# Hybrid attention step: RMS norm, input projection, two attention branches, output projection

A Trainium2 kernel in Tile, and a series of changes to it. Each change is traced through the code, then its result is given.

The kernel normalises nine token tiles, transposes them on TensorE and splits each value into a high and a low float32r part. The input projection accumulates products of those parts in PSUM, first directly for the slices in `NB`, then as seven block products per weight pair, then unit by unit. Keys, values and gates pass through DRAM to two attention branches, and a final blocked product with `w_out` adds the residual and stores `y_p` and `y_s`. In `wpool`, weight splits rotate through the tags `wraw`, `whi` and `wlo`, each with two slots. The framework derives every semaphore from recorded reads and writes, and a slot passes on only when all accessors of its earlier tile are done.

## The kernel

This version passes the check below. Parts that the changes do not touch are left out, as marked.

~~~python
from contextlib import ExitStack
import concourse.bass as bass
import concourse.tile as tile
from concourse import mybir
from concourse._compat import with_exitstack
from concourse.masks import make_identity
F32 = mybir.dt.float32
F32R = mybir.dt.float32r
AF = mybir.ActivationFunctionType
OP = mybir.AluOpType
AX = mybir.AxisListType
PS = bass.MemoryType.PSUM
DR = bass.MemoryType.DRAM
D = 1024
KT = 8
NP = 1024
NS = 64
T = NP + NS
NT = 9
PAST = 512
NPAIR = 4
EPS = 1e-6
BIG = 1e30
CH = [(0, 384), (384, 768), (768, 1088)]
HF = T // 2
XC = [(0, 256), (256, HF)]
@with_exitstack
def hybrid_step_kernel(ctx: ExitStack, tc: tile.TileContext, x_prompt, x_sample, c_sbk, c_sbv, c_cbk, c_cbv,
                       norm_w, w_in, q_norm_w, k_norm_w, rel_bias, w_proj_sb, w_proj_cb, w_out,
                       y_p, y_s, o_sbk_p, o_sbv_p, o_cbk_p, o_cbv_p, o_sbk_s, o_sbv_s, o_cbk_s, o_cbv_s):
    nc = tc.nc
    V, A, G, TE, SP = nc.vector, nc.scalar, nc.gpsimd, nc.tensor, nc.sync
# ... lines 33 to 37 left out
    o_sbk_p, o_sbv_p, o_cbk_p, o_cbv_p, o_sbk_s, o_sbv_s, o_cbk_s, o_cbv_s = (
        a[0, 0].rearrange("t h d -> t (h d)")
        for a in (o_sbk_p, o_sbv_p, o_cbk_p, o_cbv_p, o_sbk_s, o_sbv_s, o_cbk_s, o_cbv_s))
    y_p, y_s = y_p[0], y_s[0]
    def rdma(out, in_):
        out, in_ = (a if isinstance(a, bass.AP) else a[:] for a in (out, in_))
        SP.dma_start(out.bitcast(F32), in_.bitcast(F32))
    def rows(t):
        return 128 if t < 8 else NS
    def tok(prompt, sample, t):
        return prompt[t * 128:(t + 1) * 128] if t < 8 else sample[:, :]
    def xc(t):
        return t * 128 if t < 4 else HF + (t - 4) * 128
    def pieces(a, b):
        out = []
        for c0, c1, n0 in ((0, 512, 0), (512, HF, NP), (HF, HF + 512, 512), (HF + 512, T, NP + 32)):
            x, y = max(a, c0), min(b, c1)
            if x < y:
                out.append((x - a, n0 + x - c0, y - x))
        return out
    dram = ctx.enter_context(tc.tile_pool(name="dram", bufs=1, space=DR))
    d_sbv = dram.tile([T, 512], F32, name="d_sbv")
    d_dv = dram.tile([T + PAST, 512], F32, name="d_dv")
    d_cbv = dram.tile([T, 512], F32, name="d_cbv")
    d_qT = {b: [dram.tile([128, 2, T], F32R, name=f"d_q{b}T{p}") for p in range(NPAIR)] for b in ("sb", "cb")}
    d_kT = {b: [dram.tile([128, 2, T], F32R, name=f"d_k{b}T{p}") for p in range(NPAIR)] for b in ("sb", "cb")}
    d_cT = {b: [dram.tile([128, 2, PAST], F32R, name=f"d_c{b}T{p}") for p in range(NPAIR)] for b in ("sb", "cb")}
    d_z = {b: [dram.tile([128, T], F32, name=f"d_z{b}{p}") for p in range(NPAIR)] for b in ("sb", "cb")}
    d_g = {b: [dram.tile([128, T], F32, name=f"d_g{b}{u}") for u in range(KT)] for b in ("sb", "cb")}
    d_o = {b: [[dram.tile([128, w], F32, name=f"d_o{b}{p}{h}") for h, w in enumerate((768, T - 768))]
               for p in range(NPAIR)] for b in ("sb", "cb")}
    d_rb = [dram.tile([128, 768], F32, name=f"d_rb{h}") for h in range(8)]
    consts = ctx.enter_context(tc.tile_pool(name="consts", bufs=1))
    def pad(pool, n):
        pool.tile([128, n // 4], F32, name=f"pad{n}", bufs=1)
    pad(consts, 96)
    ident = consts.tile([128, 128], F32, name="ident")
    make_identity(nc, ident)
    pad(consts, 64)
    wpool = ctx.enter_context(tc.tile_pool(name="wp", bufs=2))
    class Weights:
        def __init__(self):
            self.src, self.raw, self.sp = {}, {}, {}
        def load(self, key, pool, src, shape, extra="", nx=1):
            raw = pool.tile(shape, F32, name="wraw" + extra, bufs=nx if extra else 2)
            SP.dma_start(raw, src)
            self.raw[key] = (raw, pool, shape, extra)
        def hi(self, key):
            raw, pool, shape, extra = self.raw[key]
            h = pool.tile(shape, F32R, name="whi" + extra, bufs=2)
            A.activation(h, raw, AF.Copy)
            self.sp[key] = (h, None)
        def lo(self, key, eng=None):
            raw, pool, shape, extra = self.raw.pop(key)
            h = self.sp[key][0]
            l = pool.tile(shape, F32R, name="wlo" + extra, bufs=2)
            (eng or G).tensor_tensor(out=l, in0=raw, in1=h[:].bitcast(F32), op=OP.subtract)
            self.sp[key] = (h, l)
        def split(self, key, eng=None):
            self.hi(key)
            self.lo(key, eng)
    W = Weights()
    def load_unit(j):
        c = units[j][1]
        W.load(("u", j), wpool, w_in[:, c:c + 128].rearrange("(k p) n -> p k n", p=128), [128, KT, 128])
    xpool = ctx.enter_context(tc.tile_pool(name="xn", bufs=1, side="right"))
    x0 = xpool.tile([128, 4, T], F32R, name="xa")
    xm = xpool.tile([128, 2, 4, T], F32R, name="xm")
    x3 = xpool.tile([128, 4, T], F32R, name="xb")
    xhl = [[x0[:], xm[:, 0]], [xm[:, 1], x3[:]]]
    def xk(s, k):
        return xhl[s][k // 4][:, k % 4]
# ... lines 110 to 115 left out
    pairs += [("copy", 5120 + 128 * j, d_g["cb"][j:j + 2]) for j in range(0, 4, 2)]
    units = [("ev_act", 5120 + 128 * j, (AF.Copy, d_g["cb"][j])) for j in range(4, KT)]
    def put_t(dst, src):
        A.activation(dst[0], src, AF.Copy)
        V.tensor_tensor(out=dst[1], in0=src, in1=dst[0].bitcast(F32), op=OP.subtract)
    def make_t(tm, pool):
        x = lambda s, h, k, c: xhl[s][h][:, k, c * HF:(c + 1) * HF].bitcast(F32)
        def put(n, k, src):
            put_t([tm[n][s][:, k] for s in range(2)], src)
        def sub(a, b, k):
            d = pool.tile([128, HF], F32, name="d")
            V.tensor_tensor(out=d, in0=x(0, *a[:1], k, a[1]), in1=x(0, *b[:1], k, b[1]), op=OP.subtract)
            V.tensor_tensor(out=d, in0=d, in1=x(1, *a[:1], k, a[1]), op=OP.add)
            V.tensor_tensor(out=d, in0=d, in1=x(1, *b[:1], k, b[1]), op=OP.subtract)
            return d
        def less(h, c, d, k):
            e = pool.tile([128, HF], F32, name="d")
            V.tensor_tensor(out=e, in0=x(0, h, k, c), in1=d, op=OP.subtract)
            V.tensor_tensor(out=e, in0=e, in1=x(1, h, k, c), op=OP.add)
            return e
        def sums_of(k):
            d = sub((0, 1), (0, 0), k)
            yield 0, k, d
            d = less(1, 1, d, k)
            yield 1, k, d
            yield 3, k, less(1, 0, d, k)
            yield 2, k, sub((1, 1), (0, 1), k)
# ... lines 143 to 150 left out
    psF = ctx.enter_context(tc.tile_pool(name="af", bufs=2, space=PS))
    with ExitStack() as ph:
        sx = ExitStack()
        natx = sx.enter_context(tc.tile_pool(name="natx", bufs=2))
        pn = ph.enter_context(tc.tile_pool(name="pn", bufs=2, side="right"))
        p1x = ExitStack()
        p1 = p1x.enter_context(tc.tile_pool(name="p1", bufs=2))
        psA = ph.enter_context(tc.tile_pool(name="p1acc", bufs=1, space=PS))
        psT = ph.enter_context(tc.tile_pool(name="p1tr", bufs=2, space=PS))
        psK = ph.enter_context(tc.tile_pool(name="p1k", bufs=1, space=PS))
        TO = [8] + list(range(8))
        NB = [1024, 2560, 2816, 2048, 2304, 1280, 3072, 3328]
        nb = len(NB)
        xts, xns, hl, cks = {}, {}, {}, {}
        def load_x(t):
            xt = p1.tile([128, D], F32, name="xt", bufs=4)
            SP.dma_start(xt[:rows(t)], tok(x_prompt, x_sample, t))
            xts[t] = xt
        def load_nat(i, h):
            W.load((i, h), wpool if h == 0 else natx,
                   w_in[h * 512:(h + 1) * 512, NB[i]:NB[i] + 256].rearrange("(k p) n -> p k n", p=128),
                   [128, 4, 256], "" if h == 0 else "x")
        load_x(8)
        nw8 = pn.tile([8, 128], F32, name="nw8", bufs=1)
# ... lines 175 to 180 left out
        half = pn.tile([128, 8], F32, name="half", bufs=1)
        G.memset(half, -0.5)
        wqk = pn.tile([128, 2, 64], F32, name="wqk", bufs=1)
        rbs = {}
        def load_rb():
            rbs[0] = p1.tile([128, 8, 257], F32, name="ck", bufs=1)
            SP.dma_start(rbs[0], rel_bias[0:1].to_broadcast([128, 8, 257]))
        def make_rb(h):
            rb = rbs[0]
            rx = p1.tile([128, 768], F32, name="rx", bufs=3)
            V.tensor_scalar(rx[:, 0:512], rb[:, h, 256:257].to_broadcast([128, 512]), -1.0, None, op0=OP.mult)
            V.tensor_scalar(rx[:, 512:768], rb[:, h, 255::-1], -1.0, None, op0=OP.mult)
            SP.dma_start(d_rb[h], rx)
        def rsqrt(dst, src, scale, n):
            G.tensor_scalar(dst, src, scale, EPS, op0=OP.mult, op1=OP.add)
            G.tensor_tensor(out=dst, in0=dst, in1=half[:src.shape[0], :n], op=OP.pow)
        rst = {}
        def prep_s(t):
            r = rows(t)
            sq = p1.tile([128, D], F32, name="sq", bufs=1)
            ms = p1.tile([128, 1], F32, name="ms", bufs=4)
            rst[t] = p1.tile([128, 1], F32, name="rs", bufs=4)
            A.activation(sq[:r], xts[t][:r], AF.Square, accum_out=ms[:r])
            rsqrt(rst[t][:r], ms[:r], 1.0 / D, 1)
        def prep_a(t):
            r = rows(t)
            xt = xts.pop(t)
            xn = p1.tile([128, D], F32, name="xn", bufs=2)
            for c in (slice(0, 512), slice(512, D)):
                V.scalar_tensor_tensor(xn[:r, c], xt[:r, c], rst[t][:r], nw[:r, c], op0=OP.mult, op1=OP.mult)
            xns[t] = xn
        xs = pn.tile([128, KT, 128], F32R, name="xs", bufs=1)
        def prep_b(t):
            r = rows(t)
            xn = xns.pop(t)
            for hf in range(2):
                pt = psT.tile([128, 4, 128], F32, name="pt")
                for k in range(4):
                    TE.transpose(pt[:, k, :r], xn[:r, (hf * 4 + k) * 128:(hf * 4 + k + 1) * 128], ident[:r, :r])
                if t == 8:
                    s = xs[:, hf * 4:hf * 4 + 4]
                    A.activation(s[:, :, 0:64], pt[:, :, :r], AF.Copy)
                    V.tensor_tensor(out=s[:, :, 64:128], in0=pt[:, :, :r], in1=s[:, :, 0:64].bitcast(F32),
                                    op=OP.subtract)
                    continue
                h, l = (xhl[s][hf][:, :, xc(t):xc(t) + r] for s in range(2))
                A.activation(h, pt[:, :, :r], AF.Copy)
                V.tensor_tensor(out=l, in0=pt[:, :, :r], in1=h.bitcast(F32), op=OP.subtract)
        def fold(pool, ps):
            n = ps.shape[-1]
            lo = pool.tile([64, 256], F32, name="fl", bufs=1)
            A.activation(lo[:, :n], ps[64:128], AF.Copy)
            V.tensor_tensor(out=lo[:, :n], in0=ps[0:64], in1=lo[:, :n], op=OP.add)
            return lo
        def evac_nat(i, t, ps):
            r = rows(t)
            if t == 8:
                ps = fold(pn, ps)
            c0 = NB[i]
            grp = c0 // 512
            n0 = c0 % 512
            if grp in (2, 6):
                v = pn.tile([128, 256], F32, name="vst", bufs=3)
                A.activation(v[:r], ps[:r, :], AF.Copy)
# ... lines 245 to 253 left out
            sq = p1.tile([128, 256], F32, name="sqn")
            ms = p1.tile([128, 4], F32, name="msn")
            rs = p1.tile([128, 4], F32, name="rsn", bufs=3)
            qn = p1.tile([128, 4, 64], F32, name="qn", bufs=5)
            A.activation(qn[:r].rearrange("p h d -> p (h d)"), ps[:r, :], AF.Copy)
            A.activation(sq[:r], ps[:r, :], AF.Square)
            V.tensor_reduce(ms[:r], sq[:r].rearrange("p (h d) -> p h d", d=64), axis=AX.X, op=OP.add)
            rsqrt(rs[:r], ms[:r], 1.0 / 64, 4)
            return qn, rs
        def norm_nat(i, t, qn, rs):
            r = rows(t)
            n0 = NB[i] % 512
            isk = 1 if NB[i] // 512 == 5 else 0
            V.tensor_tensor(out=qn[:r], in0=qn[:r], in1=rs[:r, :, None].to_broadcast([r, 4, 64]), op=OP.mult)
            V.tensor_tensor(out=qn[:r], in0=qn[:r], in1=wqk[:r, None, isk, :].to_broadcast([r, 4, 64]),
                            op=OP.mult)
            if isk:
                if t == 8:
# ... lines 272 to 275 left out
        def post_nat(i, t, qn):
# ... lines 277 to 280 left out
            if t in (8, 4):
                hl[0] = p1.tile([128, 2, 2, 576], F32R, name="hl", bufs=3)
            h = hl[0]
            pt = psK.tile([128, 2, 128], F32, name="pk")
# ... lines 285 to 287 left out
            c = 512 if t == 8 else (t % 4) * 128
            o = slice(c, c + r)
            A.activation(h[:, :, 0, o], pt[:, :, :r], AF.Copy)
            V.tensor_tensor(out=h[:, :, 1, o], in0=pt[:, :, :r], in1=h[:, :, 0, o].bitcast(F32), op=OP.subtract)
            dst = (d_kT if isk else d_qT)["cb"]
# ... lines 293 to 297 left out
        def cache_load(b):
            src = c_sbk if b == "sb" else c_cbk
            ck = p1.tile([128, 4, 512], F32, name="ck", bufs=1)
            SP.dma_start(ck, src.rearrange("(t p) c -> p t c", p=128))
            cks[b] = ck
        def cache_pair(b, p):
            pt = psK.tile([128, 4, 128], F32, name="pc")
            for t in range(4):
                TE.transpose(pt[:, t], cks[b][:, t, p * 128:(p + 1) * 128], ident)
            h = p1.tile([128, 2, 512], F32R, name="hc", bufs=1)
            A.activation(h[:, 0], pt[:].rearrange("p t c -> p (t c)"), AF.Copy)
            V.tensor_tensor(out=h[:, 1], in0=pt[:].rearrange("p t c -> p (t c)"), in1=h[:, 0].bitcast(F32),
                            op=OP.subtract)
            rdma(d_cT[b][p], h)
        raws, blk, sums = {}, {}, {}
        def load_raw(n):
# ... lines 314 to 320 left out
            raws[n] = (natx if own else wpool).tile([128, 4, 256], F32, name="wrawx" if own else "wraw",
                                                    bufs=1 if own else 2)
            SP.dma_start(raws[n], w_in[h * 512:(h + 1) * 512, c:c + 256].rearrange("(k p) n -> p k n", p=128))
        def presum(n):
            i, s = divmod(n, 7)
            if i >= len(pairs) or s not in (1, 4, 6):
                return
            a, b = slice(0, 128), slice(128, 256)
            r1, r2 = raws[2 * i], raws[2 * i + 1]
            def total(x, y, op):
                d = ws.tile([128, 4, 128], F32, name="ws")
                V.tensor_tensor(out=d, in0=x, in1=y, op=op)
                return d[:]
            if s == 1:
                sums[1] = total(r1[:, :, b], r2[:, :, b], OP.add)
                sums[2] = total(sums[1], r1[:, :, a], OP.subtract)
            elif s == 4:
# ... lines 338 to 341 left out
        def prep(n):
            i, s = divmod(n, 7)
            if i >= len(pairs):
                return
            a, b = slice(0, 128), slice(128, 256)
            r1, r2 = raws[2 * i], raws[2 * i + 1] if s else None
            if s == 0:
# ... lines 349 to 353 left out
            else:
                src = sums[{1: 2, 2: 1, 4: 3, 6: 4}[s]]
            shape = [128, 2, 4, 128]
            if s in (2, 3, 4):
                t = natx.tile(shape, F32R, name="wlox" if s == 3 else "whix", bufs=2)
            else:
                t = wpool.tile(shape, F32R, name="whi" if s in (0, 5) else "wlo", bufs=2)
            A.activation(t[:, 0], src, AF.Copy)
            G.tensor_tensor(out=t[:, 1], in0=src, in1=t[:, 0].bitcast(F32), op=OP.subtract)
            blk[n] = t
# ... lines 364 to 366 left out
        idle = psK.tile([128, 4, 128], F32, name="pc")
        def beat(n):
            for k in range(n):
                TE.matmul(idle[:, k % 4], ident, ident, start=True, stop=True)
        beat(4)
        nwt = pn.tile([128, 8], F32, name="nwt", bufs=1)
        spread = [psF.tile([128, 512], F32, name="acc") for c in range(2)]
# ... lines 374 to 376 left out
        nw = p1.tile([128, D], F32, name="nw", bufs=1)
        for c in range(2):
            for k in range(4):
                TE.transpose(spread[c][:, k * 128:(k + 1) * 128],
                             nwt[:, 4 * c + k:4 * c + k + 1].to_broadcast([128, 128]), ident)
            V.tensor_copy(nw[:, c * 512:(c + 1) * 512], spread[c])
        beat(5)
        prep_s(8)
        prep_a(8)
        prep_s(0)
        prep_b(8)
        beat(3)
        prep_a(0)
        W.hi((0, 0))
        W.hi((0, 1))
        W.lo((0, 0), V)
        W.lo((0, 1), V)
        load_x(4)
        pend, raw1 = [], None
        def ready(j):
            if 2 < j < 7:
                prep_a(j + 1)
            prep_b(j)
            if j == 0:
                prep_s(1)
            if j < 3:
                prep_a(j + 1)
            if j + 2 < 8:
                prep_s(j + 2)
            if j + 5 < 8:
                load_x(j + 5)
        def product(ps, t, ns, k, n, first, last):
            w = W.sp[i, k // 4][n // (ns - 1)][:, k % 4]
            x = xs[:, k] if t == 8 else xk(n % 2, k)[:, xc(t):xc(t) + rows(t)]
            TE.matmul(ps, x, w, start=first, stop=last)
        for i in range(nb):
            for ti, t in enumerate(TO):
                r = rows(t)
                last = (i, ti) >= (nb - 1, NT - 3)
                ps = (psA if ti % 3 == 2 and not last else psF).tile([128, 512], F32, name="acc")[:, :256]
                ns = 2 if t == 8 else 3
                steps = [(k, n) for k in range(KT) for n in range(ns)]
                if i == 0:
                    steps.sort(key=lambda e: (e[1], e[0]))
                    if ti == 0:
                        part8, steps = steps[12:], steps[:12]
                for m, (k, n) in enumerate(steps):
                    if i == 0 and m == (4, 20, 18, 14, 10, 6, 2, 0, -1)[ti]:
                        ready(ti)
                    if i == 0 and ti == 1 and m == 8:
                        for m8, e in enumerate(part8):
                            product(ps8, 8, 2, *e, False, m8 == 3)
                    product(ps, t, ns, k, n, m == 0, ti + i > 0 and m == len(steps) - 1)
                if i == 0 and ti == 0:
                    ps8 = ps
                    continue
                if i == 0 and ti == 1:
                    evac_nat(0, 8, ps8)
                if len(pend) >= 3 or (pend and pend[0][0] < i and ti > 3):
                    post_nat(*pend.pop(0))
                got = evac_nat(i, t, ps)
                if raw1:
# ... lines 439 to 459 left out
                if i >= 5 and p1x is not None and not pend and not raw1 and ti >= 3:
                    p1x.close()
                    p1x = None
                    tp = sx.enter_context(tc.tile_pool(name="tp", bufs=1))
                    pad(tp, 64)
                    tms = [[tp.tile([128, 4, HF], F32R, name=f"t{n}{s}") for s in "hl"] for n in range(4)]
                    ws = sx.enter_context(tc.tile_pool(name="ws", bufs=3))
                    tq = ph.enter_context(tc.tile_pool(name="tq", bufs=3))
# ... lines 468 to 497 left out
    with ExitStack() as ph:
        up = ph.enter_context(tc.tile_pool(name="a2u", bufs=3, side="right"))
        psB = ph.enter_context(tc.tile_pool(name="a2p", bufs=1, space=PS))
        LEAD, HB = 5, 4
        later = []
        def soon(n, f):
            later.append([n, f])
        def step():
            for e in later[:]:
                e[0] -= 1
                if e[0] < 0:
                    later.remove(e)
                    e[1]()
        def stores(pair, half, c, src, dst):
            a, b = XC[c]
            for o, n0, n in pieces(half * HF + a, half * HF + b):
                pair(dst[..., n0:n0 + n], src[..., o:o + n])
        def emit(i, w, half, c, src, ps):
# ... lines 516 to 518 left out
            if kind in ("sig", "silu", "copy"):
                sg = up.tile([128, 2, 288], F32R, name="hl", bufs=HB)[:, 0].bitcast(F32)
# ... lines 521 to 525 left out
            h = up.tile([128, 2, 288], F32R, name="hl", bufs=HB)
# ... lines 527 to 534 left out
            if ps:
                kf = up.tile([128, 288], F32, name="kf", bufs=2)
                V.tensor_copy(kf[:, :n], src[:, :n])
            def out():
                pt = psF.tile([128, 512], F32, name="acc")
                ko = up.tile([128, 2, 128], F32, name="ko", bufs=4)
# ... lines 541 to 543 left out
                if c == 1:
                    TE.transpose(pt[:32, 256:384], kf[:, 256:288], ident)
                    kos = up.tile([32, 128], F32, name="kos", bufs=2)
# ... lines 547 to 553 left out
        def dv_load(r0, rows_, cur, prev, c):
            a, b = (up.tile([128, 256], F32, name=x, bufs=3) for x in ("dva", "dvb"))
# ... lines 556 to 565 left out
        def dv_sub():
            r0, r, c, a, b = dvs.pop(0)
            G.tensor_tensor(out=a[:r], in0=a[:r], in1=b[:r], op=OP.subtract)
            soon(0, lambda: SP.dma_start(d_dv[r0:r0 + r, c], a[:r]))
# ... lines 570 to 576 left out
        def dv_step(load):
            if load and dv_jobs:
                dv_load(*dv_jobs.pop(0))
            elif not load and (len(dvs) > 1 or dvs and not dv_jobs):
                dv_sub()
# ... lines 582 to 589 left out
        BANK = "1231223"
        for i in range(len(pairs)):
            bank, s1, u2, u3 = {}, {}, {}, {}
            for s in range(7):
# ... lines 594 to 604 left out
                for c, (a, b) in enumerate(XC):
                    m = b - a
                    if s < 3:
                        bank[BANK[s], c] = psB.tile([128, 512], F32, name=f"b{BANK[s]}{c}")
# ... lines 609 to 613 left out
                    if s == 0:
                        s1[c] = up.tile([128, 288], F32, name="s1")
                        A.activation(s1[c][:, :m], ps[:, :m], AF.Copy)
                    elif s in (1, 4):
                        u = up.tile([128, 288], F32, name="u2" if s == 1 else "u3")
# ... lines 619 to 637 left out
    ak = att.enter_context(tc.tile_pool(name="ak", bufs=2))
    pad(ak, 64)
    am = att.enter_context(tc.tile_pool(name="am", bufs=2))
    pad(am, 64)
    psZ = att.enter_context(tc.tile_pool(name="az", bufs=3, space=PS))
    psT = att.enter_context(tc.tile_pool(name="at", bufs=2, space=PS))
    psO = att.enter_context(tc.tile_pool(name="ao", bufs=1, space=PS))
    ab = att.enter_context(tc.tile_pool(name="ab", bufs=1))
    sbx = ExitStack()
    ax = sbx.enter_context(tc.tile_pool(name="axs", bufs=2))
    imp = ax.tile([128, NP], F32, name="imp", bufs=1)
    G.memset(imp[:, 0:896], 0.0)
    V.tensor_tensor_scan(imp[:, 896:1024], ident, ident, 0.0, op0=OP.max, op1=OP.max)
    ims = ax.tile([128, 576], F32, name="ims", bufs=1)
# ... lines 652 to 654 left out
    vl = ax.tile([128, NPAIR, 16], F32, name="vl", bufs=1)
    vrow = ax.tile([16, 512], F32, name="vrow", bufs=1)
    def load_vl():
        SP.dma_start(vrow[0:8], d_sbv[0:NP].rearrange("(t q) c -> t q c", q=128)[:, 127])
        SP.dma_start(vrow[8:9], d_sbv[T - 1:T])
    def make_vl():
        pt = psT.tile([128, 4, 128], F32, name="pt")
        for p in range(NPAIR):
            TE.transpose(pt[:, p, 0:9], vrow[0:9, p * 128:(p + 1) * 128], ident[0:9, 0:9])
        V.tensor_copy(vl[:, :, 0:9], pt[:, :, 0:9])
    deferred = []
    def flush(every=False):
        todo = deferred[:]
        deferred.clear()
        for n, f in todo:
            if n <= 0 or every:
                f()
            else:
                deferred.append((n - 1, f))
    def store_later(dst, src, n=0):
        deferred.append((0, lambda: G.dma_start(dst, src)))
    def place_k(dst, src, o0, o1, a, b):
        for hd in range(2):
            for m in range(2):
                rdma(dst[m * 64:m * 64 + 64, hd, a:b], src[hd * 64:hd * 64 + 64, m, o0:o1])
    def place_q(dst, src, o0, o1):
        for hd in range(2):
            h = slice(64 * hd, 64 * hd + 64)
            if o0 == NP:
                rdma(dst[h, :, h], src[h, :, o0:o1])
                continue
            for dup in range(2):
                rdma(dst[dup * 64:dup * 64 + 64, 2 * hd:2 * hd + 2, 0:o1 - o0], src[h, :, o0:o1])
    SQ, KS, VP, BI, st, wT, zts = {}, {}, {}, {}, {}, {}, {}
    sqs = am.tile([128, 2, 128], F32R, name="sqs", bufs=1)
    G.memset(sqs[:].bitcast(F32), 0.0)
    def alloc_q(key, ci):
        if ci == 3:
            SQ[key, 3] = sqs
        else:
            n = min(CH[ci][1], NP) - CH[ci][0]
            SQ[key, ci] = am.tile([128, 4, n], F32R, name=f"sq{ci}", bufs=2 if ci == 2 else 1)
        return SQ[key, ci]
    def alloc_k(key, s):
        if s:
            KS[key, 1] = ak.tile([128, 2, 576], F32R, name="kss", bufs=1)
        else:
            KS[key, 0] = ak.tile([128, 2, NP], F32R, name="ks", bufs=2)
        return KS[key, s]
    def load_v(b, p):
        src, cache, n0 = (d_dv, d_dv[NP:NP + PAST], NP + PAST) if b == "sb" else (d_cbv, c_cbv, NP)
        c = slice(p * 128, (p + 1) * 128)
        vp = am.tile([128, 8, 128], F32, name="vp", bufs=2)
        vs = am.tile([128, 5, 128], F32, name="vs", bufs=1)
        SP.dma_start(vp, src[0:NP, c].rearrange("(t q) c -> q t c", q=128))
        SP.dma_start(vs[:, 0:4], cache[:, c].rearrange("(t q) c -> q t c", q=128))
        SP.dma_start(vs[0:64, 4], src[n0:n0 + NS, c])
        VP[b, p] = (vp, vs)
    def load_q(b, p, ci):
        x, y = CH[ci] if ci < 3 else (NP, T)
        if ci < 3:
            y = min(y, NP)
        place_q(alloc_q((b, p), ci), d_qT[b][p][:], x, y)
    def load_k(b, p, s):
        if s:
            ks = alloc_k((b, p), 1)
            rdma(ks[:, :, 0:512], d_cT[b][p])
            rdma(ks[:, :, 512:576], d_kT[b][p][:, :, NP:T])
        else:
            place_k(alloc_k((b, p), 0), d_kT[b][p][:], 0, NP, 0, NP)
    def ev_act(func, dst, ci, a, b, ps):
        n = b - a
        sg = am.tile([128, 384], F32, name="sg", bufs=3)
        A.activation(sg[:, :n], ps[:, :n], func)
        for o, n0, m in pieces(a, b):
            store_later(dst[:, n0:n0 + m], sg[:, o:o + m])
    KIND = {"ev_act": ev_act}
    late = {}
    ogq = []
    tick, when = [0], {}
    def og_step(now, force=False):
        if now:
            tick[0] += 1
# ... lines 738 to 747 left out
    def run_fill():
        for j, (kind, c, args) in enumerate(units):
            wh, wl = W.sp.pop(("u", j))
            for ci, (a, b) in enumerate(CH):
                ps = psF.tile([128, 512], F32, name="acc")
                for k in range(KT):
                    for n, (w, x) in enumerate(((wh, 0), (wh, 1), (wl, 0))):
                        TE.matmul(ps[:, :b - a], w[:, k], xk(x, k)[:, a:b], start=k == 0 and n == 0,
                                  stop=k == KT - 1 and n == 2)
                        if ci == k == n == 0 and j + 1 == len(units):
                            load_og("sb", 0, late["y"])
                            late["tbx"] = ExitStack()
                            late["tbp"] = late["tbx"].enter_context(tc.tile_pool(name="tbp", bufs=1, side="right"))
# ... lines 761 to 776 left out
        late["tbt"] = xpool.tile([128, KT, T], F32, name="xm")
# ... lines 778 to 781 left out
    def og(b, s, p):
        return xhl[s][s][:, p] if b == "sb" else late["og"][s][:, p]
    def tb(u):
        return late["tbt"][:, u]
    def load_proj(i):
        if i < 8:
# ... lines 788 to 792 left out
            raw = wpool.tile([128, 4, 256], F32, name="wraw")
# ... lines 794 to 798 left out
    def load_og(b, ci, stage, ps=range(NPAIR)):
        a, e = CH[ci]
        for p in ps:
            if b == "sb":
                ots[ci, p] = stage.tile([128, 384], F32, name="ot", bufs=4)
            elif p % 2 == 0:
                t = stage.tile([128, 2, 384], F32, name="ot", bufs=2)
                ots[ci, p], ots[ci, p + 1] = t[:, 0], t[:, 1]
            SP.dma_start(ots[ci, p][:, :e - a], d_o[b][p][ci // 2][:, a - 768 * (ci // 2):e - 768 * (ci // 2)])
            when[b, ci, p] = tick[0]
    def og_hi(b, ci, p):
        a, e = CH[ci]
        A.activation(og(b, 0, p)[:, a:e], ots[ci, p][:, :e - a], AF.Copy)
    def og_lo(b, ci, p):
        a, e = CH[ci]
        ot = ots.pop((ci, p))
        (V if p % 2 and (b, ci) not in (("cb", 0), ("cb", 1)) else G).tensor_tensor(out=og(b, 1, p)[:, a:e], in0=ot[:, :e - a],
                                          in1=og(b, 0, p)[:, a:e].bitcast(F32), op=OP.subtract)
    def make_og(b, ci):
        for p in range(NPAIR):
            og_hi(b, ci, p)
            og_lo(b, ci, p)
    gts = {}
    def load_gate(pool, name, key, us, ci):
        a, e = CH[ci]
        gts[key] = pool.tile([128, 2, 384], F32, name=name, bufs=2)
        for w, d in enumerate(us):
            SP.dma_start(gts[key][:, w, :e - a], d[:, a:e])
    def proj_sb(pool):
# ... lines 828 to 831 left out
        for j, (i, ci) in enumerate(order):
# ... lines 833 to 839 left out
            for uu in range(2):
                cw = slice(uu * 128, uu * 128 + 128)
                ps = psF.tile([128, 512], F32, name="acc")
# ... lines 843 to 855 left out
    def load_gcb(j):
        if j < 12:
            i, ci = divmod(j, 3)
            load_gate(*((late["tbp"], "gt") if j % 4 < 2 else (late["y"], "ot")), ("cb", j),
                      (d_g["cb"][i], d_g["cb"][i + 4]), ci)
    def sig(j):
        if j < 12:
            a, e = CH[j % 3]
            t = gts["cb", j][:, :, :e - a]
            A.activation(t, t, AF.Sigmoid)
    def proj_cb(j):
# ... lines 867 to 878 left out
        if ci:
            ps = late["psB"].tile([128, 2, 512], F32, name=f"b{ci + 1}")
            pp = [ps[:, uu] for uu in range(2)]
        else:
            pp = [late["psA"].tile([128, 512], F32, name=f"b1{uu}") for uu in range(2)]
# ... lines 884 to 895 left out
    def kept(u, a, e):
        hh, hl = late["h"][u // 4]
        return hh[:, u % 4, a:e], hl[:, u % 4, a:e], tb(u)[:, a:e]
    def keep_hi(j):
        i, ci = divmod(j, 3)
        a, e = CH[ci]
        for u, z in ((i, 512), (i + 4, NP)):
            if a < min(e, z):
                hh, _, f = kept(u, a, min(e, z))
                A.activation(hh, f, AF.Copy)
    def keep_lo(j):
        i, ci = divmod(j, 3)
        a, e = CH[ci]
        for u, z in ((i, 512), (i + 4, NP)):
            if a < min(e, z):
                hh, hl, f = kept(u, a, min(e, z))
                G.tensor_tensor(out=hl, in0=f, in1=hh.bitcast(F32), op=OP.subtract)
    def sums_h(k):
        f, tk = late["tbt"], late["tk"][k]
        x = lambda h, c: f[:, k + 4 * h, 512 * c:512 * c + 512]
        d = [psF.tile([128, 512], F32, name="acc")[:] for _ in range(2)]
        def high(n):
            for j in range(2):
                A.activation(tk[:, 0, n + j], d[j], AF.Copy)
        def low(n):
            for j in range(2):
                V.tensor_tensor(out=tk[:, 1, n + j], in0=d[j], in1=tk[:, 0, n + j].bitcast(F32), op=OP.subtract)
# ... lines 923 to 950 left out
    def band(b, t):
        if t == 8:
            return 0, 576
        if b == "sb":
            return 0, (t + 1) * 128
        k0 = max(0, t - 4)
        return k0, (t + 1 - k0) * 128
    def qk(i):
# ... lines 959 to 963 left out
        be = am.tile([128, NP], F32, name="be", bufs=5)
# ... lines 965 to 968 left out
        if b == "cb":
            kp = am.tile([128, 4], F32, name="sm", bufs=6)
            bt = BI[2 * p + hd] if t < 8 else BI["s", p]
            off = 0 if t == 8 else 640 - n
        for j, (x, y) in enumerate(hs):
            z = psZ.tile([128, 512], F32, name="z")
# ... lines 975 to 986 left out
    def soft(i):
        n = band(*seq[i][::2])[1]
        be, kp = st[i]
        j = 1 if n > 512 else 0
        A.activation(be[:, :n], be[:, :n], AF.Exp, bias=kp[:, j:j + 1], scale=-1.0, accum_out=kp[:, 2:3])
# ... lines 992 to 1002 left out
    def wbase(b, j):
        return max(0, 2 * j - 4) if b == "cb" and j < 4 else 0
    flip = [0]
    def tr(i):
# ... lines 1007 to 1017 left out
        for g, kbs in groups.items():
            wk = (b, p, j, hd, g)
            if wk not in wT:
                wT[wk] = ak.tile([128, 4, 256], F32, name="wT", bufs=6)
            w = wT[wk]
            pt = psT.tile([128, 4, 128], F32, name="pt")
# ... lines 1024 to 1038 left out
    def load_z(b, p, j):
        zt = ak.tile([128, 256], F32, name="zt", bufs=4)
        nq = 256 if j < 4 else 64
        SP.dma_start(zt[:, :nq], d_z[b][p][:, 256 * j:256 * j + nq])
        zts[b, p, j] = zt
    def av(b, p, j):
        o = psO.tile([128, 256], F32, name="o")
# ... lines 1046 to 1097 left out
    def load_bias(h):
        bt = ab.tile([128, 640], F32, name="bias", bufs=4)
# ... lines 1100 to 1104 left out
        if h % 2:
            bs = BI["s", h // 2] = ab.tile([128, 576], F32, name="bsm", bufs=1)
# ... lines 1107 to 1118 left out
    FP = 180
# ... lines 1120 to 1129 left out
    LAG = 4
    avq = []
    for i in range(len(seq) + LAG + 2):
        m = 0
        if i < len(seq):
            b, p, t, hd = seq[i]
            if b == "cb" and p == 0 and t == 8 and hd == 0:
                sbx.close()
                yst = ExitStack()
                late["y"] = yst.enter_context(tc.tile_pool(name="ay", bufs=2))
# ... lines 1140 to 1175 left out
    hp = ctx.enter_context(tc.tile_pool(name="hp", bufs=1))
    wslot = lambda n, dt=F32: hp.tile([128, 4, 256], dt, name=f"wo{n}")
# ... lines 1178 to 1180 left out
    tk = late["tk"] = [hp.tile([128, 2, 4, 512], F32R, name=f"tk{k}") for k in range(3)]
    late["h"] = {0: [hp.tile([128, 4, 512], F32R, name=f"h0{s}") for s in "hl"]}
    m4 = ExitStack()
    gp = m4.enter_context(tc.tile_pool(name="ogc", bufs=1))
    late["og"] = [gp.tile([128, NPAIR, T], F32R, name=f"og{s}") for s in range(2)]
    late["y"] = m4.enter_context(tc.tile_pool(name="p4", bufs=2))
    oraw, oblk, osum = {}, {}, {}
    def w_quarter(i, r, w):
        c = 512 * i + 256 * w
        return w_out[512 * r:512 * r + 512, c:c + 256].rearrange("(k p) n -> p k n", p=128)
    def load_ow(n, pool, name, bufs=None):
        oraw[n] = pool.tile([128, 4, 256], F32, name=name, bufs=bufs)
        SP.dma_start(oraw[n], w_quarter(*n))
    _lp = load_proj
    def load_proj(i):
        if i < 8:
            _lp(i)
        else:
            load_ow((0, i - 8, 0), wpool, "wraw", 2)
    OP_ = [0, 3, 2, 1, 4, "b", 5, 6]
    def prep_o(n, eng=G):
# ... lines 1202 to 1206 left out
        def total(name, x, y, op):
            d = (late["ev"][1][:, 8:12] if name is None
                 else late["ow2"].tile([128, 4, 256], F32, name=name, bufs=1)[:])
            V.tensor_tensor(out=d, in0=x, in1=y, op=op)
            return d
# ... lines 1212 to 1221 left out
        if q % 4 < 2:
            h, l = (wpool.tile([128, 4, 256], F32R, name=x, bufs=2) for x in ("whi", "wlo"))
# ... lines 1224 to 1229 left out
    for ci in range(3):
# ... lines 1231 to 1233 left out
        if ci == 2:
# ... lines 1235 to 1237 left out
            late["h"][1] = [xpool.tile([128, 4, T], F32R, name=f"x{s}") for s in "ab"]
# ... lines 1239 to 1244 left out
    psA = late["psA"] = ctx.enter_context(tc.tile_pool(name="o5", bufs=1, space=PS))
    late["psB"] = m4.enter_context(tc.tile_pool(name="p5", bufs=1, space=PS))
# ... lines 1247 to 1270 left out
    psB = ctx.enter_context(tc.tile_pool(name="o6", bufs=1, space=PS))
    ow1 = late["ow"] = ctx.enter_context(tc.tile_pool(name="ow1", bufs=2))
    s1 = [ow1.tile([128, 2, 256], F32, name="s1", bufs=2) for _ in range(2)]
    hs = ow1.tile([128, KT, 128], F32R, name="hs", bufs=1)
    load_ow((0, 0, 1), ow1, "qraw", 2)
    load_ow((0, 1, 1), ow1, "qraw", 2)
    ow = late["ow2"] = ctx.enter_context(tc.tile_pool(name="ow2", bufs=2))
    slots = [ow.tile([128, 2, 256], F32, name="xr", bufs=2) for _ in range(2)]
    osum[1] = wsum[2][:]
    tk.append(ow1.tile([128, 2, 4, 512], F32R, name="tk3", bufs=1))
    def parts_hs():
        f = late["tbt"][:, :, NP:T]
        A.activation(hs[:, :, 0:64], f, AF.Copy)
        G.tensor_tensor(out=hs[:, :, 64:128], in0=f, in1=hs[:, :, 0:64].bitcast(F32), op=OP.subtract)
    def last_sums():
# ... lines 1286 to 1295 left out
        late["ev"] = xpool.tile([128, 34, 256], F32, name="xm")
        late["ev"] = [late["ev"][:, 17 * j:17 * j + 17] for j in range(2)]
    xrs = {}
    def load_r(i, w, half, c=0, eng=A):
        cs = slice(512 * i + 256 * w, 512 * i + 256 * w + 256)
        if half is None:
            xrs[i, w, None, 0] = ow.tile([64, 256], F32, name="xs", bufs=1)
            eng.dma_start(xrs[i, w, None, 0], x_sample[:, cs])
            return
        xr = xrs[i, w, half, c] = slots.pop(0)
        slots.append(xr)
        a = 512 * half + 256 * c
        eng.dma_start(xr, x_prompt[a:a + 256, cs].rearrange("(t q) n -> q t n", q=128))
    def store_y(i, w, half, c, y):
        cs = slice(512 * i + 256 * w, 512 * i + 256 * w + 256)
        a = 512 * half + 256 * c
        A.dma_start(y_p[a:a + 256, cs].rearrange("(t q) n -> q t n", q=128), y)
    h0, h1 = late["h"][0], late["h"][1]
    left = {0: lambda s, k: h0[s][:, k], 1: lambda s, k: tk[k][:, s, 3], 2: lambda s, k: tk[k][:, s, 0],
            3: lambda s, k: h1[s][:, k, 0:512], 4: lambda s, k: tk[k][:, s, 1], 5: lambda s, k: tk[k][:, s, 2],
            6: lambda s, k: h1[s][:, k, 512:1024]}
    OB = {0: 1, 1: 2, 2: 3, 3: 1, 4: 2, 5: 2, 6: 3}
    for c in range(2):
        load_r(0, 0, 0, c, SP)
    load_r(0, 0, None, 0, SP)
    def parts():
        ev, ev2 = late["ev"]
        return ([ev[:, 2 * c:2 * c + 2] for c in range(2)], [ev[:, 4 + 2 * c:6 + 2 * c] for c in range(2)],
                [e[:, 12 + 2 * j:14 + 2 * j] for j in range(2) for e in (ev, ev2)])
    for i in range(2):
# ... lines 1326 to 1328 left out
        for q, s in enumerate(OP_):
# ... lines 1330 to 1332 left out
            if i == 0:
# ... lines 1334 to 1338 left out
                elif q == 6:
                    load_ow((1, 1, 1), ow1, "qraw", 2)
            wh, wl = oblk.pop(n)
            if n == 0:
                first = wh, wl
            for c in range(2) if s != "b" else ():
                if s < 3:
                    bank[OB[s], c] = (psB if s else psA).tile([128, 2, 256], F32, name=f"b{OB[s]}{c}")
                ps = bank[OB[s], c]
                for t in range(2):
                    ts_ = slice((2 * c + t) * 128, (2 * c + t) * 128 + 128)
                    for k in range(4):
                        for e, (xs_, wt_) in enumerate(((0, wh), (1, wh), (0, wl))):
# ... lines 1352 to 1354 left out
                if s == 0:
                    A.activation(s1[c], p, AF.Copy)
                    if n == 0 and c == 0:
                        next(tjobs)
# ... lines 1359 to 1364 left out
                elif s == 1:
                    V.tensor_tensor(out=u2[c], in0=p, in1=s1[c], op=OP.add)
                elif s == 4:
                    V.tensor_tensor(out=u3[c], in0=p, in1=s1[c], op=OP.add)
                    V.tensor_tensor(out=u3[c], in0=bank[3, c][:], in1=u3[c], op=OP.add)
                if s in (3, 4, 5, 6):
                    w, half = {3: (0, 0), 4: (1, 1), 5: (1, 0), 6: (0, 1)}[s]
                    ys.append(ys.pop(0))
                    y = ys[-1]
                    x = {3: xrs.pop((i, w, half, c)) if s == 3 else None, 4: None, 5: s1[c], 6: u2[c]}[s]
                    if s == 4:
                        p, x = u3[c], xrs.pop((i, 1, 1, c))
                    V.tensor_tensor(out=y, in0=p, in1=x, op=OP.add)
                    store_y(i, w, half, c, y)
            for s_, wh, wl in ([] if n == 0 else [(0,) + first, (3, wh, wl)] if n == 1 else
                               [(s, wh, wl)] if s in (0, 3, "b", 5) else []):
                w = 0 if s_ in (0, 3) else 1
                r = 0 if s_ in (0, "b") else 1
                if r == 0:
                    sam[w] = (psB.tile([128, 2, 256], F32, name="b20")[:, 0] if n < 2
                              else psF.tile([128, 512], F32, name="acc")[:, :256])
# ... lines 1386 to 1389 left out
                if r == 1:
                    cs = slice(512 * i + 256 * w, 512 * i + 256 * w + 256)
                    lo = ow.tile([64, 256], F32, name="fl", bufs=1)
                    A.activation(lo, sam[w][64:128], AF.Copy)
                    V.tensor_tensor(out=lo, in0=sam[w][0:64], in1=lo, op=OP.add)
                    V.tensor_tensor(out=lo, in0=lo, in1=xrs.pop((i, w, None, 0)), op=OP.add)
                    A.dma_start(y_s[:, cs], lo)
            if s == "b":
                for c in range(2):
                    for w, half, x in ((1, 0, s1), (0, 1, u2)):
                        V.tensor_tensor(out=x[c], in0=x[c], in1=xrs.pop((i, w, half, c)), op=OP.add)
                continue
            for nxt in {3: ((i, 1, 1),), 1: ((i, 1, 0),), 2: ((i, 0, 1),), 5: ((1, 0, 0),) if i == 0 else ()}.get(s, ()):
                for c in range(2):
# ... lines 1404 to 1408 left out
_INS = ['x_prompt', 'x_sample', 'cache_sb_k', 'cache_sb_v', 'cache_cb_k', 'cache_cb_v', 'norm_w', 'w_in',
        'q_norm_w', 'k_norm_w', 'rel_bias', 'w_proj_sb', 'w_proj_cb', 'w_out']
_OUTS = [(1, 1024, 1024), (1, 64, 1024),
         (1, 1, 1024, 8, 64), (1, 1, 1024, 8, 64), (1, 1, 512, 8, 64), (1, 1, 512, 8, 64),
         (1, 1, 64, 8, 64), (1, 1, 64, 8, 64), (1, 1, 64, 8, 64), (1, 1, 64, 8, 64)]
def kernel(**inputs):
# ... lines 1415 to 1417 left out
    from concourse.bass_utils import run_bass_kernel_spmd as _run
    nc = _bacc.Bacc("TRN2", target_bir_lowering=False, num_devices=1, dynamic_dma_scratch_size=1024)
    arrays, args = {}, []
    for name in _INS:
        a = _np.ascontiguousarray(inputs[name])
        arrays[f"in_{name}_dram"] = a
        args.append(nc.dram_tensor(f"in_{name}_dram", a.shape, mybir.dt.from_np(a.dtype),
                                   kind="ExternalInput").ap())
    for i, shape in enumerate(_OUTS):
        args.append(nc.dram_tensor(f"out_{i}_dram", shape, F32, kind="ExternalOutput").ap())
# ... lines 1428 to 1432 left out
~~~

## The check

Each version is built for the chip and then run in the instruction-level simulator with its race detector on. The run must end, and the outputs must be finite and agree with the reference within bounds. A version can fail by a data race (a PSUM bank conflict among them), a semaphore race, a deadlock, NaN or inf, wrong values, a read of memory that it has not written, or a refusal by the build. The simulator fills memory that was never written with NaN and refuses most reads of bytes that still belong to an earlier tile. Tile gives a tile its slot at its first write; tiles of one tag take their slots in the order in which the code first writes them, while other ready work may be reordered; a deadlock over slots is found when the kernel is built.

## Change 1, to the kernel above

~~~diff
--- before.py
+++ after.py
@@ -240,8 +240,9 @@
             grp = c0 // 512
             n0 = c0 % 512
             if grp in (2, 6):
-                v = pn.tile([128, 256], F32, name="vst", bufs=3)
-                A.activation(v[:r], ps[:r, :], AF.Copy)
+                v = ps if t == 8 else pn.tile([128, 256], F32, name="vst", bufs=3)
+                if t < 8:
+                    A.activation(v, ps, AF.Copy)
                 dst = d_sbv if grp == 2 else d_cbv
                 SP.dma_start(dst[t * 128:t * 128 + r, n0:n0 + 256], v[:r])
                 if grp == 2:
~~~

For `t == 8` the change stores the folded tile `fl` straight to DRAM instead of copying it into `vst` first, and the copy for other tiles now names `v` and `ps` without `[:r]`. Two things are to be checked: whether the single `fl` slot stays unwritten until every DMA reading it as `v` has finished, and whether `v[:r]` is a fully written SBUF source of matching shape in both cases.

`fold` takes `lo = pool.tile([64, 256], F32, name="fl", bufs=1)` afresh on each call, and `evac_nat` calls it once per `i`, at `t == 8`. `SP.dma_start(dst[t * 128:t * 128 + r, n0:n0 + 256], v[:r])` now reads that tile and so is one of its accessors. The next first write to the slot is `A.activation(lo[:, :n], ps[64:128], AF.Copy)` for the following `i`. It waits for the release, which needs every accessor complete; the Trainium skill's page "DMA: Bandwidth & Descriptors" states that a DMA's full semaphore increment means its data has landed. The store depends on the add in `fold` and on nothing written after it, so no circle forms.

For `t == 8`, `n` is 256 and `r` is 64: copy and add fill all 64 × 256 elements of `fl`, and the destination is rows 1024 to 1087 by 256 columns. For `t < 8`, `r` is 128, `ps` is 128 × 256 and `v` is `[128, 256]`, so the whole-tile copy fills exactly `v[:r]`. Both sources lie in SBUF, since `pn` is an SBUF pool.

Verdict: it passes the check.

Result: the version passed the check.

## Change 2, to the kernel above

This one passes the check and is taken as given; a later change starts from it.

~~~diff
--- before.py
+++ after.py
@@ -82,10 +82,12 @@
             raw = pool.tile(shape, F32, name="wraw" + extra, bufs=nx if extra else 2)
             SP.dma_start(raw, src)
             self.raw[key] = (raw, pool, shape, extra)
-        def hi(self, key):
+        def hi(self, key, cuts=1):
             raw, pool, shape, extra = self.raw[key]
             h = pool.tile(shape, F32R, name="whi" + extra, bufs=2)
-            A.activation(h, raw, AF.Copy)
+            for j in range(cuts):
+                k = slice(shape[1] // cuts * j, shape[1] // cuts * (j + 1))
+                A.activation(h[:, k], raw[:, k], AF.Copy)
             self.sp[key] = (h, None)
         def lo(self, key, eng=None):
             raw, pool, shape, extra = self.raw.pop(key)
~~~

## Change 3, to the kernel above

~~~diff
--- before.py
+++ after.py
@@ -1374,6 +1374,13 @@
                     x = {3: xrs.pop((i, w, half, c)) if s == 3 else None, 4: None, 5: s1[c], 6: u2[c]}[s]
                     if s == 4:
                         p, x = u3[c], xrs.pop((i, 1, 1, c))
+                    if (i, s, c) == (1, 6, 1):
+                        a = 512 * half + 256 * c
+                        for t, eng in ((0, A), (1, A)):
+                            V.tensor_tensor(out=y[:, t], in0=p[:, t], in1=x[:, t], op=OP.add)
+                            eng.dma_start(y_p[a + 128 * t:a + 128 * t + 128,
+                                              512 * i + 256 * w:512 * i + 256 * w + 256], y[:, t])
+                        continue
                     V.tensor_tensor(out=y, in0=p, in1=x, op=OP.add)
                     store_y(i, w, half, c, y)
             for s_, wh, wl in ([] if n == 0 else [(0,) + first, (3, wh, wl)] if n == 1 else
~~~

The change splits the add and store of `y` at `(i, s, c) == (1, 6, 1)` into two halves, each with its own DMA on the ACT queue. Two things are to be checked: whether the two row ranges of `y_p` match what `store_y` writes from `y[:, t]`, and whether `continue` skips nothing but the whole-tile add and store.

At `s == 6` the table gives `w, half` as `(0, 1)`, so with `c` equal to 1 `a` is 512 + 256 = 768. `store_y` pairs `y[q, t]` with row `a + 128 * t + q` through `rearrange("(t q) n -> q t n", q=128)`, in columns 512 to 767. The new stores name rows 768 to 895 from `y[:, 0]` and 896 to 1023 from `y[:, 1]`, with the same columns. Each `V.tensor_tensor` writes the `[128, 256]` piece that the DMA after it reads, and that dependency orders the pair. The two DMAs touch disjoint rows, so their order of completion has no bearing.

`continue` stands outside `for t, eng in ((0, A), (1, A)):`, so it acts on `for c in range(2)`. Below it in that loop stand only `V.tensor_tensor(out=y, in0=p, in1=x, op=OP.add)` and `store_y(i, w, half, c, y)`, and both jobs are already done by halves. `ys` is rotated and `x` fetched above it. The loops over `s_` and `nxt` sit one level out and still execute.

Verdict: it passes the check.

Result: the version passed the check.

## Change 4, on top of change 1

~~~diff
--- before.py
+++ after.py
@@ -82,10 +82,12 @@
             raw = pool.tile(shape, F32, name="wraw" + extra, bufs=nx if extra else 2)
             SP.dma_start(raw, src)
             self.raw[key] = (raw, pool, shape, extra)
-        def hi(self, key):
+        def hi(self, key, cuts=1):
             raw, pool, shape, extra = self.raw[key]
             h = pool.tile(shape, F32R, name="whi" + extra, bufs=2)
-            A.activation(h, raw, AF.Copy)
+            for j in range(cuts):
+                k = slice(4 // cuts * j, 4 // cuts * (j + 1))
+                A.activation(h[:, k], raw[:, k], AF.Copy)
             self.sp[key] = (h, None)
         def lo(self, key, eng=None):
             raw, pool, shape, extra = self.raw.pop(key)
@@ -202,15 +204,17 @@
             rst[t] = p1.tile([128, 1], F32, name="rs", bufs=4)
             A.activation(sq[:r], xts[t][:r], AF.Square, accum_out=ms[:r])
             rsqrt(rst[t][:r], ms[:r], 1.0 / D, 1)
-        def prep_a(t):
+        def prep_a(t, halves=(0, 1)):
             r = rows(t)
-            xt = xts.pop(t)
-            xn = p1.tile([128, D], F32, name="xn", bufs=2)
-            for c in (slice(0, 512), slice(512, D)):
-                V.scalar_tensor_tensor(xn[:r, c], xt[:r, c], rst[t][:r], nw[:r, c], op0=OP.mult, op1=OP.mult)
-            xns[t] = xn
+            if t not in xns:
+                xns[t] = p1.tile([128, D], F32, name="xn", bufs=2)
+            for hf in halves:
+                c = slice(512 * hf, 512 * hf + 512)
+                V.scalar_tensor_tensor(xns[t][:r, c], xts[t][:r, c], rst[t][:r], nw[:r, c], op0=OP.mult, op1=OP.mult)
+            if halves[-1] == 1:
+                del xts[t]
         xs = pn.tile([128, KT, 128], F32R, name="xs", bufs=1)
-        def prep_b(t):
+        def prep_b(t, between=None):
             r = rows(t)
             xn = xns.pop(t)
             for hf in range(2):
@@ -220,6 +224,8 @@
                 if t == 8:
                     s = xs[:, hf * 4:hf * 4 + 4]
                     A.activation(s[:, :, 0:64], pt[:, :, :r], AF.Copy)
+                    if hf:
+                        between()
                     V.tensor_tensor(out=s[:, :, 64:128], in0=pt[:, :, :r], in1=s[:, :, 0:64].bitcast(F32),
                                     op=OP.subtract)
                     continue
@@ -385,10 +391,10 @@
         prep_s(8)
         prep_a(8)
         prep_s(0)
-        prep_b(8)
+        prep_b(8, lambda: prep_a(0, (0,)))
         beat(3)
-        prep_a(0)
-        W.hi((0, 0))
+        prep_a(0, (1,))
+        W.hi((0, 0), 1)
         W.hi((0, 1))
         W.lo((0, 0), V)
         W.lo((0, 1), V)
@@ -1375,6 +1381,13 @@
                     x = {3: xrs.pop((i, w, half, c)) if s == 3 else None, 4: None, 5: s1[c], 6: u2[c]}[s]
                     if s == 4:
                         p, x = u3[c], xrs.pop((i, 1, 1, c))
+                    if (i, s, c) == (1, 6, 1):
+                        a = 512 * half + 256 * c
+                        for t, eng in ((0, A), (1, SP)):
+                            V.tensor_tensor(out=y[:, t], in0=p[:, t], in1=x[:, t], op=OP.add)
+                            eng.dma_start(y_p[a + 128 * t:a + 128 * t + 128,
+                                              512 * i + 256 * w:512 * i + 256 * w + 256], y[:, t])
+                        continue
                     V.tensor_tensor(out=y, in0=p, in1=x, op=OP.add)
                     store_y(i, w, half, c, y)
             for s_, wh, wl in ([] if n == 0 else [(0,) + first, (3, wh, wl)] if n == 1 else
~~~

The change slices the copy in `hi` by `cuts`, computes tile 0's first `prep_a` half inside `prep_b(8)`, and splits the last `y_p` store over two queues. Two things are to be checked: whether `hi` writes every part of `h` that `lo` and the matmuls read, for each shape loaded, and whether `xns[0]` gets both halves before `prep_b(0)` reads it.

`load_nat` passes `[128, 4, 256]`, and `W.hi((0, 0), 1)` copies `0:4` there, the whole of dim 1. `load_unit` passes `[128, KT, 128]` with `KT = 8`. For any `cuts` the last bound is `4 // cuts * cuts`, never above 4, so a unit's `h` is written at indices 0 to 3 only: 2048 of its 4096 bytes per partition. `lo` then reads `in1=h[:].bitcast(F32)`, indices 0 to 7. The tag `whi` in `wpool` has two slots, and `prep` fills them earlier with `[128, 2, 4, 128]` tiles, also 4096 bytes. Bytes 2048 to 4095 still belong to such a tile, as its `t[:, 1]`, so the read is refused. A chip would take these stale low parts as weights for `k` 4 to 7.

`between()` calls `prep_a(0, (0,))`, which allocates `xns[0]` and writes columns 0 to 511. `prep_a(0, (1,))` writes 512 to 1023. `prep_b(0)` is reached only through `ready(0)` in the product loop, after both, so this place holds and the break is in `whi`.

Verdict: it reads memory that it has not written, or goes out of bounds.

Result: the version read memory that it had not written, or went out of bounds.

~~~text
RuntimeError: Attempt to read data for sbuf tensor whi_7078 (id: 796) accessed memory that's potentially conflicting with
  - whi_6773 (line 367, id: 768)
~~~

## Change 5, on top of change 3

~~~diff
--- before.py
+++ after.py
@@ -82,10 +82,12 @@
             raw = pool.tile(shape, F32, name="wraw" + extra, bufs=nx if extra else 2)
             SP.dma_start(raw, src)
             self.raw[key] = (raw, pool, shape, extra)
-        def hi(self, key):
+        def hi(self, key, cuts=1):
             raw, pool, shape, extra = self.raw[key]
             h = pool.tile(shape, F32R, name="whi" + extra, bufs=2)
-            A.activation(h, raw, AF.Copy)
+            for j in range(cuts):
+                k = slice(4 // cuts * j, 4 // cuts * (j + 1))
+                A.activation(h[:, k], raw[:, k], AF.Copy)
             self.sp[key] = (h, None)
         def lo(self, key, eng=None):
             raw, pool, shape, extra = self.raw.pop(key)
@@ -202,15 +204,17 @@
             rst[t] = p1.tile([128, 1], F32, name="rs", bufs=4)
             A.activation(sq[:r], xts[t][:r], AF.Square, accum_out=ms[:r])
             rsqrt(rst[t][:r], ms[:r], 1.0 / D, 1)
-        def prep_a(t):
+        def prep_a(t, halves=(0, 1)):
             r = rows(t)
-            xt = xts.pop(t)
-            xn = p1.tile([128, D], F32, name="xn", bufs=2)
-            for c in (slice(0, 512), slice(512, D)):
-                V.scalar_tensor_tensor(xn[:r, c], xt[:r, c], rst[t][:r], nw[:r, c], op0=OP.mult, op1=OP.mult)
-            xns[t] = xn
+            if t not in xns:
+                xns[t] = p1.tile([128, D], F32, name="xn", bufs=2)
+            for hf in halves:
+                c = slice(512 * hf, 512 * hf + 512)
+                V.scalar_tensor_tensor(xns[t][:r, c], xts[t][:r, c], rst[t][:r], nw[:r, c], op0=OP.mult, op1=OP.mult)
+            if halves[-1] == 1:
+                del xts[t]
         xs = pn.tile([128, KT, 128], F32R, name="xs", bufs=1)
-        def prep_b(t):
+        def prep_b(t, between=None):
             r = rows(t)
             xn = xns.pop(t)
             for hf in range(2):
@@ -220,6 +224,8 @@
                 if t == 8:
                     s = xs[:, hf * 4:hf * 4 + 4]
                     A.activation(s[:, :, 0:64], pt[:, :, :r], AF.Copy)
+                    if hf:
+                        between()
                     V.tensor_tensor(out=s[:, :, 64:128], in0=pt[:, :, :r], in1=s[:, :, 0:64].bitcast(F32),
                                     op=OP.subtract)
                     continue
@@ -240,8 +246,9 @@
             grp = c0 // 512
             n0 = c0 % 512
             if grp in (2, 6):
-                v = pn.tile([128, 256], F32, name="vst", bufs=3)
-                A.activation(v[:r], ps[:r, :], AF.Copy)
+                v = ps if t == 8 else pn.tile([128, 256], F32, name="vst", bufs=3)
+                if t < 8:
+                    A.activation(v, ps, AF.Copy)
                 dst = d_sbv if grp == 2 else d_cbv
                 SP.dma_start(dst[t * 128:t * 128 + r, n0:n0 + 256], v[:r])
                 if grp == 2:
@@ -384,10 +391,10 @@
         prep_s(8)
         prep_a(8)
         prep_s(0)
-        prep_b(8)
+        prep_b(8, lambda: prep_a(0, (0,)))
         beat(3)
-        prep_a(0)
-        W.hi((0, 0))
+        prep_a(0, (1,))
+        W.hi((0, 0), 2)
         W.hi((0, 1))
         W.lo((0, 0), V)
         W.lo((0, 1), V)
~~~

The change slices the copy in `hi`, moves half of `prep_a(0)` into `prep_b(8)`, and stores `fl` directly as `v` for `t == 8`. Two things are to be checked: whether `fl` keeps its contents until every DMA that reads `v` has finished, and whether the slices in `hi` cover the whole of `h` for each shape that `load` receives.

`fold` allocates `fl` with `bufs=1` once per `i`, and its copy and add write all 64 × 256 elements. With `r` equal to 64, `SP.dma_start(dst[t * 128:t * 128 + r, n0:n0 + 256], v[:r])` reads exactly those. The next write to the slot, the ACT copy in the next `fold`, needs the tile's release, which counts this DMA among the accessors. `fl` keeps its contents.

`W.hi((0, 0), 2)` meets `[128, 4, 256]`: `4 // 2` is 2, the slices are `0:2` and `2:4`, and `h` is full. A unit's tile comes from `load_unit` as `[128, KT, 128]`, dim 1 of length 8. Whatever `cuts` is, the last slice ends at 4 or below, so indices 4 to 7, bytes 2048 to 4095 per partition, are never written. In `lo`, `in1=h[:].bitcast(F32)` reads all eight. The slot is one of two of tag `whi` in `wpool`, and its upper half still belongs to a `[128, 2, 4, 128]` tile that `prep` wrote, which is what the read touches. On the chip the wrong weights would go into the unit's matmuls.

Verdict: it reads memory that it has not written, or goes out of bounds.

Result: the version read memory that it had not written, or went out of bounds.

~~~text
RuntimeError: Attempt to read data for sbuf tensor whi_7079 (id: 796) accessed memory that's potentially conflicting with
  - whi_6774 (line 367, id: 768)
~~~

## Change 6, on top of change 2

~~~diff
--- before.py
+++ after.py
@@ -204,15 +204,17 @@
             rst[t] = p1.tile([128, 1], F32, name="rs", bufs=4)
             A.activation(sq[:r], xts[t][:r], AF.Square, accum_out=ms[:r])
             rsqrt(rst[t][:r], ms[:r], 1.0 / D, 1)
-        def prep_a(t):
+        def prep_a(t, halves=(0, 1)):
             r = rows(t)
-            xt = xts.pop(t)
-            xn = p1.tile([128, D], F32, name="xn", bufs=2)
-            for c in (slice(0, 512), slice(512, D)):
-                V.scalar_tensor_tensor(xn[:r, c], xt[:r, c], rst[t][:r], nw[:r, c], op0=OP.mult, op1=OP.mult)
-            xns[t] = xn
+            if t not in xns:
+                xns[t] = p1.tile([128, D], F32, name="xn", bufs=2)
+            for hf in halves:
+                c = slice(512 * hf, 512 * hf + 512)
+                V.scalar_tensor_tensor(xns[t][:r, c], xts[t][:r, c], rst[t][:r], nw[:r, c], op0=OP.mult, op1=OP.mult)
+            if halves[-1] == 1:
+                del xts[t]
         xs = pn.tile([128, KT, 128], F32R, name="xs", bufs=1)
-        def prep_b(t):
+        def prep_b(t, between=None):
             r = rows(t)
             xn = xns.pop(t)
             for hf in range(2):
@@ -222,6 +224,8 @@
                 if t == 8:
                     s = xs[:, hf * 4:hf * 4 + 4]
                     A.activation(s[:, :, 0:64], pt[:, :, :r], AF.Copy)
+                    if hf:
+                        between()
                     V.tensor_tensor(out=s[:, :, 64:128], in0=pt[:, :, :r], in1=s[:, :, 0:64].bitcast(F32),
                                     op=OP.subtract)
                     continue
@@ -242,8 +246,9 @@
             grp = c0 // 512
             n0 = c0 % 512
             if grp in (2, 6):
-                v = pn.tile([128, 256], F32, name="vst", bufs=3)
-                A.activation(v[:r], ps[:r, :], AF.Copy)
+                v = ps if t == 8 else pn.tile([128, 256], F32, name="vst", bufs=3)
+                if t < 8:
+                    A.activation(v, ps, AF.Copy)
                 dst = d_sbv if grp == 2 else d_cbv
                 SP.dma_start(dst[t * 128:t * 128 + r, n0:n0 + 256], v[:r])
                 if grp == 2:
@@ -386,10 +391,10 @@
         prep_s(8)
         prep_a(8)
         prep_s(0)
-        prep_b(8)
+        prep_b(8, lambda: prep_a(0, (0,)))
         beat(3)
-        prep_a(0)
-        W.hi((0, 0))
+        prep_a(0, (1,))
+        W.hi((0, 0), 2)
         W.hi((0, 1))
         W.lo((0, 0), V)
         W.lo((0, 1), V)
@@ -1376,6 +1381,13 @@
                     x = {3: xrs.pop((i, w, half, c)) if s == 3 else None, 4: None, 5: s1[c], 6: u2[c]}[s]
                     if s == 4:
                         p, x = u3[c], xrs.pop((i, 1, 1, c))
+                    if (i, s, c) == (1, 6, 1):
+                        a = 512 * half + 256 * c
+                        for t, eng in ((0, A), (1, SP)):
+                            V.tensor_tensor(out=y[:, t], in0=p[:, t], in1=x[:, t], op=OP.add)
+                            eng.dma_start(y_p[a + 128 * t:a + 128 * t + 128,
+                                              512 * i + 256 * w:512 * i + 256 * w + 256], y[:, t])
+                        continue
                     V.tensor_tensor(out=y, in0=p, in1=x, op=OP.add)
                     store_y(i, w, half, c, y)
             for s_, wh, wl in ([] if n == 0 else [(0,) + first, (3, wh, wl)] if n == 1 else
~~~

The change moves half of `prep_a(0)` into `prep_b(8)`, copies the first weight in two cuts, stores `fl` directly as `v`, and splits the last `y_p` store. Two things are to be checked: whether the order of first writes to the two `xn` slots lets each tile's readers finish, and whether `fl` holds its data until the DMAs that read `v` are done.

`xn` has `bufs=2`. Its first writes come in the order tile 8 (`prep_a(8)`), tile 0 (`prep_a(0, (0,))`, through `between()` when `hf` is 1), tile 1 (in `ready(0)`), tile 2 (in `ready(1)`). Tiles 8 and 0 fill both slots. Tile 1 waits for the eight transposes of `prep_b(8)`, all written ahead of it; tile 2 waits for those of `prep_b(0)`, which `ready(0)` places before `prep_a(1)`. `prep_a(0, (0,))` reads only `xts[0]`, `rst[0]` and `nw`, all made before `prep_b(8)`, so no reader waits on a later slot. `prep_a(0, (1,))` finds 0 in `xns` and fills columns 512 to 1023 of the same tile.

`fl` has one slot, and `fold` writes it once per `i`. For `t == 8` the DMA from `v[:r]` reads its 64 × 256 elements after the add. The ACT copy in the next `fold` needs the release of the old tile, which counts every DMA from `v`. Between them stand eight token tiles of the same `i`, none of which writes `fl`.

The two remaining edits hold as well. `W.hi((0, 0), 2)` takes its slices from `shape[1]`, here 4, so `0:2` and `2:4` fill `h`, and units keep the default `0:8`. Each half of the last `y` is stored after its own add, to rows 768 to 895 and 896 to 1023.

Verdict: it passes the check.

Result: the version passed the check.

## Change 7, on top of change 6

~~~diff
--- before.py
+++ after.py
@@ -1381,13 +1381,6 @@
                     x = {3: xrs.pop((i, w, half, c)) if s == 3 else None, 4: None, 5: s1[c], 6: u2[c]}[s]
                     if s == 4:
                         p, x = u3[c], xrs.pop((i, 1, 1, c))
-                    if (i, s, c) == (1, 6, 1):
-                        a = 512 * half + 256 * c
-                        for t, eng in ((0, A), (1, SP)):
-                            V.tensor_tensor(out=y[:, t], in0=p[:, t], in1=x[:, t], op=OP.add)
-                            eng.dma_start(y_p[a + 128 * t:a + 128 * t + 128,
-                                              512 * i + 256 * w:512 * i + 256 * w + 256], y[:, t])
-                        continue
                     V.tensor_tensor(out=y, in0=p, in1=x, op=OP.add)
                     store_y(i, w, half, c, y)
             for s_, wh, wl in ([] if n == 0 else [(0,) + first, (3, wh, wl)] if n == 1 else
~~~

The change removes the split add and store at `(1, 6, 1)`, so that case uses the whole-tile add and `store_y` again. Two things are to be checked: whether `store_y` writes both row blocks of `y_p` from a fully written `y`, and whether the direct store of `fl` as `v`, which stays, is finished before `fold` writes that slot again.

At `(1, 6, 1)` `ps` is a `[128, 2, 256]` bank tile, and `p` has the shape of `s1[c]`, into which `A.activation(s1[c], p, AF.Copy)` copies the `p` of `s == 0`. `x` is `u2[c]`, which `s == 1` fills from `p` and `s1[c]` and step `"b"` adds the residual to; `OP_` places both before 6. `V.tensor_tensor(out=y, in0=p, in1=x, op=OP.add)` therefore writes both `t` planes of `y`. `store_y` has `a` = 512 + 256 = 768, and `"(t q) n -> q t n"` sends plane 0 to rows 768 to 895 and plane 1 to rows 896 to 1023, columns 512 to 767. Its DMA depends on the add, so `y` is whole when read.

`v = ps if t == 8 else pn.tile([128, 256], F32, name="vst", bufs=3)` leaves `fl` as the source of `SP.dma_start(dst[t * 128:t * 128 + r, n0:n0 + 256], v[:r])`. `fold` runs once per `i`, and its first write into the single slot waits for the earlier tile's release. That release needs the DMA complete, and the DMA depends on the earlier add, not on a later write.

Verdict: it passes the check.

Result: the version passed the check.

## Change 8, on top of change 6

~~~diff
--- before.py
+++ after.py
@@ -86,7 +86,7 @@
             raw, pool, shape, extra = self.raw[key]
             h = pool.tile(shape, F32R, name="whi" + extra, bufs=2)
             for j in range(cuts):
-                k = slice(shape[1] // cuts * j, shape[1] // cuts * (j + 1))
+                k = slice(4 // cuts * j, 4 // cuts * (j + 1))
                 A.activation(h[:, k], raw[:, k], AF.Copy)
             self.sp[key] = (h, None)
         def lo(self, key, eng=None):
@@ -246,9 +246,8 @@
             grp = c0 // 512
             n0 = c0 % 512
             if grp in (2, 6):
-                v = ps if t == 8 else pn.tile([128, 256], F32, name="vst", bufs=3)
-                if t < 8:
-                    A.activation(v, ps, AF.Copy)
+                v = pn.tile([128, 256], F32, name="vst", bufs=3)
+                A.activation(v[:r], ps[:r, :], AF.Copy)
                 dst = d_sbv if grp == 2 else d_cbv
                 SP.dma_start(dst[t * 128:t * 128 + r, n0:n0 + 256], v[:r])
                 if grp == 2:
@@ -1381,7 +1380,7 @@
                     x = {3: xrs.pop((i, w, half, c)) if s == 3 else None, 4: None, 5: s1[c], 6: u2[c]}[s]
                     if s == 4:
                         p, x = u3[c], xrs.pop((i, 1, 1, c))
-                    if (i, s, c) == (1, 6, 1):
+                    if False:
                         a = 512 * half + 256 * c
                         for t, eng in ((0, A), (1, SP)):
                             V.tensor_tensor(out=y[:, t], in0=p[:, t], in1=x[:, t], op=OP.add)
~~~

The change computes the slices in `hi` from 4 instead of `shape[1]`, restores the `vst` copy for every `t`, and sets the split-store condition to `False`. Two things are to be checked: whether `v[:r]` is written in full before its DMAs read it, and whether the slices in `hi` reach every index of `h` that `lo` and the matmuls use.

`A.activation(v[:r], ps[:r, :], AF.Copy)` writes 128 rows of `vst` for `t < 8` and 64 rows for `t == 8`, where `ps` is `fl`. `SP.dma_start(dst[t * 128:t * 128 + r, n0:n0 + 256], v[:r])` reads the same rows and 256 columns and depends on the copy, so it reads no row of `v` unwritten.

In `hi` the slices end at `4 // cuts * cuts`, at most 4. `load_nat` gives dim 1 the length 4, so `0:2` and `2:4` from `W.hi((0, 0), 2)` fill that tile. `load_unit` gives `[128, KT, 128]` with `KT = 8`: indices 4 to 7 of `h`, 4 × 128 × 4 = 2048 bytes per partition, are never written. `lo` reads `h[:]` whole, and `run_fill` uses `w[:, k]` for all eight `k`. The two `whi` slots of `wpool` have held `prep`'s `[128, 2, 4, 128]` tiles, and the unwritten half still belongs to one of them. The read of `h` in `lo` meets foreign bytes; on a chip these would be stale weights.

Verdict: it reads memory that it has not written, or goes out of bounds.

Result: the version read memory that it had not written, or went out of bounds.

~~~text
RuntimeError: Attempt to read data for sbuf tensor whi_7087 (id: 800) accessed memory that's potentially conflicting with
  - whi_6782 (line 366, id: 772)
~~~
